# A change to a kernel

A Trainium2 kernel in Tile. Each change is traced through the code before it is run; then its result is given, and at the end why.

## The inputs

From the reference program:

~~~python
D_MODEL = 1024
BATCH = 1
SEQ = 1024
DEPTH = 1
GRID_W = 64
N_HEADS = 8
HEAD_DIM = 64
ATTN_W = N_HEADS * HEAD_DIM
NA_WIN_H = 8
NA_WIN_W = 16
SSM_W = 512
SSM_GROUP = 16
SSM_GROUPS = SSM_W // SSM_GROUP
SSM_STATE = 64
N_DIR = 2
DT_MIN = 1e-3
DT_MAX = 1e-1
LAMBDA_RE_MAX = -1e-4
N_BRANCH = 2
IN_COLS = 3 * ATTN_W + SSM_W + N_BRANCH * D_MODEL
D_FF = 2816
PLE_DIM = 256
RMS_EPS = 1e-6
kernel_name = "hybrid_natten_s5_macaron_block"
~~~

The reference program's inputs, by name, type and shape:

~~~text
x: float32 [1, 1024, 1024]
p: float32 [1, 1, 1024, 256]
ffn1_norm: float32 [1, 1024]
ffn1_w_gate: float32 [1, 1024, 2816]
ffn1_w_up: float32 [1, 1024, 2816]
ffn1_w_down: float32 [1, 2816, 1024]
mix_norm: float32 [1, 1024]
w_in: float32 [1, 1024, 4096]
na_rpb: float32 [1, 8, 15, 31]
ssm_lam_re: float32 [1, 2, 32, 64]
ssm_lam_im: float32 [1, 2, 32, 64]
ssm_log_dt: float32 [1, 2, 32]
ssm_b_re: float32 [1, 2, 32, 64, 16]
ssm_b_im: float32 [1, 2, 32, 64, 16]
ssm_c_re: float32 [1, 2, 32, 16, 64]
ssm_c_im: float32 [1, 2, 32, 16, 64]
ssm_d: float32 [1, 512]
ssm_glu_w: float32 [1, 512, 512]
ssm_glu_b: float32 [1, 512]
w_attn_out: float32 [1, 512, 1024]
w_ssm_out: float32 [1, 512, 1024]
w_out: float32 [1, 1024, 1024]
ffn2_norm: float32 [1, 1024]
ffn2_w_gate: float32 [1, 1024, 2816]
ffn2_w_up: float32 [1, 1024, 2816]
ffn2_w_down: float32 [1, 2816, 1024]
ple_norm: float32 [1, 1024]
ple_w_gate: float32 [1, 1024, 1024]
ple_w_proj: float32 [1, 256, 1024]
final_norm: float32 [1024]
~~~

## The kernel

This version passes the check below. Parts that the changes do not touch are left out, as marked.

~~~python
import math
from contextlib import ExitStack, nullcontext
import concourse.bass as bass
import concourse.tile as tile
from concourse import mybir
from concourse._compat import with_exitstack
F32 = mybir.dt.float32
F32R = mybir.dt.float32r
I32 = mybir.dt.int32
AF = mybir.ActivationFunctionType
ALU = mybir.AluOpType
PSUM = bass.MemoryType.PSUM
DRAM = bass.MemoryType.DRAM
P = 128
SEQ = 1024
HT = 512
NF = 22
NK = 8
NH = 8
GRID = 64
L = 8
NCH = SEQ // L
NPAIR = 16
NPD = 32
XP = 2 * (NCH + 1)
XR = NPAIR * XP
# ... lines 27 to 33 stand in the diff
def encoder_block(ctx, tc, I, out):
    nc = tc.nc
    V, A, G, T = nc.vector, nc.scalar, nc.gpsimd, nc.tensor
    sb = ctx.enter_context(tc.tile_pool(name="sb", bufs=1))
    ps = ctx.enter_context(tc.tile_pool(name="ps", bufs=8, space=PSUM))
    dr = ctx.enter_context(tc.tile_pool(name="dr", bufs=1, space=DRAM))
    def const(name, shape, cols=16):
        n = math.prod(shape[1:])
        t = sb.tile([shape[0], -(-n // cols) * cols], F32, name=name)[:, 0:n]
        if len(shape) == 2:
            return t
        dims = " ".join("abcd"[:len(shape) - 1])
        return t.rearrange(f"p ({dims}) -> p {dims}", **dict(zip("bcd", shape[2:])))
    def tl(tag, bufs, shape, dt=F32, name=None):
        return sb.tile(shape, dt, tag=tag, bufs=bufs, name=name or tag)
# ... lines 49 to 52 left out
    def at(kind, shape, dt, name):
        pool, tag, bufs = cur[kind]
        return pool.tile(list(shape), dt, tag=tag, bufs=bufs, name=name)
    def tst(name="st"):
        return at("st", [P, 1024], F32, name)
    def tw(name, shape=(P, 1024), dt=F32R):
        return at("w", shape, dt, name)
    def thid(name, shape=(P, HT), dt=F32R):
        return at("hid", shape, dt, name)
    def tmp(name, shape=(P, HT), dt=F32):
        return at("tmp", shape, dt, name)
    def tmq(name, shape=(P, HT)):
        return at("tmp", shape, F32, name)
    def bank(name):
        return ps.tile([P, HT], F32, tag="ps", name=name)
    def dtile(name, shape):
        return dr.tile(list(shape), F32, name=name)
    gains = const("gains", [P, 5, NK])
    nc.scalar.dma_start(gains, I["gains"])
    V.tensor_scalar(gains, gains, -0.5, None, ALU.mult)
    ones = const("ones", [P, P])
    V.memset(ones, 1.0 / SEQ)
    eps = const("eps", [P, 2])
    dummy = eps[:, 1:2]
    eps = eps[:, 0:1]
    V.memset(eps, 1.0e-6)
    A.activation(dummy, eps, AF.Copy)
    ident = const("ident", [P, P])
    glub = const("glub", [P, 4], 64)
    h_d = dtile("h_d", [P, NK * SEQ])
    u_d = dtile("u_d", [NPD, P, NCH])
# ... lines 84 to 90 stand in the diff
    y2_d = dtile("y2_d", [512, SEQ])
    f_d = dtile("f_d", [NPAIR, P, 512])
    e_d = dtile("e_d", [NPD, P, 384])
    side = {"gen": None, "wait": 0}
    def start(gen):
        side["gen"], side["wait"] = gen, next(gen, None)
        if side["wait"] is None:
            side["gen"] = None
    def tick():
        if side["gen"] is None:
            return
        side["wait"] -= 1
        if side["wait"] <= 0:
            gen, side["gen"] = side["gen"], None
            w = next(gen, None)
            if w is not None:
                side["gen"], side["wait"] = gen, w
# ... lines 108 to 110 left out
    def drain():
        gen, side["gen"] = side["gen"], None
        if gen is not None:
            for _ in gen:
                pass
    def split(hi, lo, src, eng=V):
        A.copy(hi, src)
        return eng.tensor_tensor(lo, src, hi.bitcast(F32), ALU.subtract)
    def ksl(k):
        return slice(k * P, (k + 1) * P)
    def loadw2(src, eng=V):
        st = tst("wst")
        nc.sync.dma_start(st, src)
        hi, lo = tw("wh"), tw("wl")
        split(hi, lo, st, eng)
        return hi, lo
    def loadw(src, eng=V):
        hi, lo = loadw2(src, eng)
        return [(hi[:, ksl(k)], lo[:, ksl(k)]) for k in range(NK)]
    def loadh(src, st_kind="tmp", w_kind="w", eng=V):
        res = []
        for i in range(2):
            st = at(st_kind, [P, HT], F32, "wsh")
            nc.sync.dma_start(st, src[:, i * HT:(i + 1) * HT])
            hi, lo = at(w_kind, [P, HT], F32R, "whh"), at(w_kind, [P, HT], F32R, "whl")
            split(hi, lo, st, eng)
            res += [(hi[:, ksl(k)], lo[:, ksl(k)]) for k in range(4)]
        return res
    def mm3(o, w, x, first, last, more=False):
        (wh, wl), (xh, xl) = w, x
        T.matmul(o, lhsT=wh, rhs=xh, start=first, stop=False, skip_group_check=more)
        T.matmul(o, lhsT=wh, rhs=xl, start=False, stop=False, skip_group_check=more)
        T.matmul(o, lhsT=wl, rhs=xh, start=False, stop=last, skip_group_check=more)
    def hsl(t):
        return slice(t * HT, (t + 1) * HT)
# ... lines 146 to 154 left out
        A.activation(r, m, AF.Abs_reciprocal_sqrt, bias=eps)
# ... lines 156 to 158 left out
    class Norm:
# ... lines 160 to 162 left out
        def add(self, j, eng=V):
            if self.acc is None:
                self.acc = thid("acc", [P, self.n], F32) if self.a0 is None else self.a0
# ... lines 166 to 170 left out
        def square(self, j, eng):
# ... lines 172 to 176 left out
            self.more.append(sq)
        def bring(self, j, last):
# ... lines 179 to 182 left out
            T.matmul(self.acc, lhsT=ones, rhs=sq, start=self.rest is None, stop=last)
            self.rest = sq
        def stat(self, r=None, summed=False):
            if summed:
                m = self.acc
            else:
                m = bank("ms")[:, 0:self.n]
                sums = [self.acc] + self.more
                for i, sq in enumerate(sums):
                    T.matmul(m, lhsT=ones, rhs=sq, start=i == 0, stop=i == len(sums) - 1)
            q = tmq("rq", [P, self.n])
            r = thid("rs", [P, self.n], F32) if r is None else r
            rstd(m, r, q)
            self.r = r
        def apply(self, gi, res, every):
            for j in range(NK):
# ... lines 199 to 203 left out
                res.append((hi, lo))
# ... lines 205 to 223 left out
    def after(n, fn):
        def gen():
            yield n
            fn()
        return gen()
# ... lines 229 to 234 left out
    class Seven:
        def __init__(self, h, gi, up=None):
# ... lines 237 to 239 left out
            if self.plain:
                self.sq = [thid("sq", dt=F32) for _ in range(NK)]
                self.blk = [[None] * 4 for _ in range(2)]
                for n in (1, 3, 0, 2):
                    for g in range(2):
                        self.blk[g][n] = at("hid", [P, HT], F32, "wblk")
                self.acc, self.rs, self.q = ([up.tile([P, HT], F32, name=n + str(t)) for t in range(2)] for n in ("acc", "rs", "q"))
                self.xg = [[tw("xg", [P, HT], F32) for _ in range(NK)], [tmp("xg") for _ in range(NK)]]
                return
            self.blk = [[at("hid", [P, HT], F32, "wblk") for _ in range(4)] for _ in range(2)]
            self.lo = [tx("wl") for _ in range(4)]
            self.nn = [Norm(h, t, thid("acc", dt=F32), thid("rs", dt=F32)) for t in range(2)]
            self.a21 = [(tx("xh"), tx("xl")) for _ in range(4)]
        def gain(self, j, t):
            A.activation(self.xg[t][j], self.h[j][t], AF.Copy, scale=gains[:, self.gi, j:j + 1])
# ... lines 255 to 258 left out
        def stat(self, t):
            m = bank("ms")
            T.matmul(m, lhsT=ones, rhs=self.acc[t], start=True, stop=True)
            rstd(m, self.rs[t], self.q[t])
        def scale(self, j, t):
            V.tensor_tensor(self.h[j][t], self.xg[t][j], self.rs[t], ALU.mult)
        def early(self):
# ... lines 266 to 270 left out
            for j in range(NK):
                self.scale(j, 0)
# ... lines 273 to 320 left out
        A.activation(blk[i], blk[i], AF.Copy, scale=-1.0)
        G.dma_start(blk[i], src, accum_op=ALU.add)
    def b_operand(blk, i, src=None):
        b11, b12, b21, b22 = blk
        if src is None and i in (2, 3, 6):
# ... lines 326 to 328 left out
        hi, lo = tw("wh", [P, HT]), tw("wl", [P, HT])
        mark["ins"] = split(hi, lo, (b21, b11, b11, b11, b22, b12, b11)[i]).ins
        if src is not None and i in (1, 2, 3):
# ... lines 332 to 337 left out
    class Ffn:
# ... lines 339 to 410 left out
        def combine(self, p, x, s1, s2, s4):
# ... lines 412 to 417 left out
            V.tensor_tensor(x["21"], x["11"], x["21"], ALU.subtract)
            self.out(p, "s3", x["21"])
        def evac_c(self, c, g, o):
            x = self.hid.setdefault(0, {})
            if g == 0:
                x[c] = tmp("c" + c)
# ... lines 424 to 428 left out
            else:
                self.combine(0, x, tmp("s1"), tmp("s2"), tmp("s4"))
        def evac_plain(self, c, g, o):
            x, r = self.hid.setdefault(0, {}), self.seven.rs[int(c[0]) - 1]
            if g == 0:
                x[c] = tmp("c" + c)
# ... lines 435 to 441 left out
        def evac_a(self, p, i, g):
# ... lines 443 to 446 left out
            if i in (0, 2, 3):
                c, a = (("11", "Z"), None, ("22", "Y"), ("12", "X"))[i]
                z[c] = tmp("c" + c)
                A.copy(z[c], o[a])
# ... lines 451 to 454 left out
            if g == 0:
                if c == "21":
                    z[c] = tmp("c21")
# ... lines 458 to 464 left out
        def load(self, item):
            if item[0] == "C":
                return
            if item[0] == "A":
                _, p, i, g = item
# ... lines 470 to 472 left out
            _, i, j = item
            raw = self.kept[i, j] = tmp("araw")
            if i < 4:
                n = (2, 0, 1, 3)[i]
                blk = self.blocks.setdefault(("d", j), [None] * 4)
                blk[n] = at("hid", [P, HT], F32, "wblk")
# ... lines 479 to 482 left out
        def prep(self, item):
            if item[0] == "C":
                _, c, g = item
                if c in ("11", "12") and not self.seven.plain:
                    for n in ((0, 2) if c == "11" else (1, 3)):
                        if ("C", g, n) in self.made:
                            continue
                        hi, lo = tw("wh", [P, HT]), self.seven.lo[n + g] if n in (0, 2) else tw("wl", [P, HT])
# ... lines 491 to 493 left out
            if item[0] == "A":
                _, p, i, g = item
                while self.stage < (1 if i < 2 else 2, 3)[p > 1]:
# ... lines 497 to 499 left out
            _, i, j = item
            raw = self.kept.pop((i, j))
            hi, lo = at("tmp", [P, HT], F32R, "ah"), at("tmp", [P, HT], F32R, "al")
            split(hi, lo, raw)
            self.made[item] = (hi, lo), b_operand(self.blocks["d", j], i)
        def need(self, *names):
            for name in names:
                while len(self.ops[name]) < 4:
                    force()
        def run_c(self, c, g):
            o = bank("gu"[g] + c)
            for half, (a, n) in enumerate((("a" + c[0] + "1", int(c[1]) - 1), ("a" + c[0] + "2", int(c[1]) + 1))):
                self.need(a)
                hi, lo = self.made["C", g, n]
                for k in range(4):
                    mm3(o, (hi[:, ksl(k)], lo[:, ksl(k)]), self.ops[a][k], half == 0 and k == 0, half == 1 and k == 3)
# ... lines 516 to 518 left out
        def run_plain(self, c):
            xg = self.seven.xg[int(c[0]) - 1]
            os_ = [bank(n + c) for n in "gu"]
            for k in range(NK):
                n = int(c[1]) - 1 + 2 * (k // 4)
                for g in range(2):
                    T.matmul(os_[g], lhsT=self.blocks[0][g][n][:, ksl(k % 4)], rhs=xg[k], start=k == 0, stop=k == NK - 1)
# ... lines 526 to 534 left out
        def run_a(self, item):
            _, p, i, g = item
            hi, lo = self.made.pop(item)
# ... lines 538 to 541 left out
            for k in range(4):
                mm3(o[ACC7[i]], (hi[:, ksl(k)], lo[:, ksl(k)]), self.ops[A7[i]][k], NEW7[i] and k == 0, k == 3, not NEW7[i])
# ... lines 544 to 546 left out
        def run_b(self, i, j, q):
# ... lines 548 to 552 left out
            mm3(o[ACC7[i], q], (hi[:, ksl(q)], lo[:, ksl(q)]), a, NEW7[i] and j == 0, j == NP2 - 1, not NEW7[i])
# ... lines 554 to 560 left out
        def run(self):
# ... lines 562 to 565 left out
            for n, item in enumerate(items):
                while nl < min(len(items), n + self.lb + 1):
                    self.load(items[nl])
                    nl += 1
                while np_ < min(len(items), n + self.la + 1 if n > (7 if self.seven.plain else 4) else 8):
# ... lines 571 to 573 left out
                if item[0] == "C" and self.seven.plain:
# ... lines 575 to 577 left out
                    continue
                if item[0] == "C":
                    self.run_c(*item[1:])
                    continue
# ... lines 582 to 585 left out
                if item == ("A", 2, 1, 0) and self.seven.plain:
                    self.combine(0, self.hid[0], tmp("s1"), tmp("s2"), tmp("s4"))
                if item[0] == "A":
                    self.run_a(item)
                    continue
                _, i, j = item
# ... lines 592 to 596 left out
                elif j == NP2 - 1:
                    for q in range(4):
                        for jj in range(NP2 - 4, NP2):
                            self.run_b(i, jj, q)
                if i == 4 and j == NP2 - 1:
                    self.t0_done()
    gen = {}
    vecs = []
    def c32(name):
        if not vecs:
            big = tmp("pvec", [P, 16, NPD])
# ... lines 608 to 614 stand in the diff
        V.tensor_scalar(x, x, -87.3, 88.0, ALU.max, ALU.min)
        V.tensor_scalar(k, x, 1.4426950408889634, None, ALU.mult)
        V.tensor_scalar(k, k, 12582912.0, None, ALU.add)
        yield 2
        V.tensor_scalar(k, k, -12582912.0, None, ALU.add)
        V.scalar_tensor_tensor(r, k, -0.693359375, x, ALU.mult, ALU.add)
        V.scalar_tensor_tensor(r, k, 2.12194440054690583e-4, r, ALU.mult, ALU.add)
        V.tensor_scalar(q, r, 1.0 / 40320.0, None, ALU.mult)
        for n in range(7, 0, -1):
            V.scalar_tensor_tensor(q, q, 1.0 / math.factorial(n), r, ALU.add, ALU.mult)
            if n in (5, 2):
# ... lines 626 to 630 left out
    def gen_params():
        prm = gconst("prm", [P, 3, NPD])
        nc.sync.dma_start(prm, I["ssm_p"])
        nc.sync.dma_start(ident, I["ident"])
        nc.sync.dma_start(glub, I["glub"])
# ... lines 636 to 661 left out
        hpi = gconst("hpi", [P, 1])
# ... lines 663 to 665 left out
        A.activation(s2, y, AF.Sin, scale=0.5)
        A.activation(c2, y, AF.Sin, scale=0.5, bias=hpi)
# ... lines 668 to 672 left out
        pw = pools["g"].tile([P, (L + 1) * 2 * NPD], F32, tag="em", bufs=1, name="pw").rearrange("p (n r g) -> p n r g", r=2, g=NPD)
# ... lines 674 to 689 left out
        fr, fi = gconst("fr", [P, NPD]), gconst("fi", [P, NPD])
# ... lines 691 to 696 left out
        V.tensor_tensor(fi, fi, t1, ALU.subtract)
        V.tensor_tensor(fi, fi, den, ALU.mult)
        yield 2
        tq = tmp("tq", [P, 4, NPD])
        n = 1
        while n < L:
            a0, a1 = pw[:, 1:n + 1, 0], pw[:, 1:n + 1, 1]
            b0 = pw[:, n:n + 1, 0].broadcast_to([P, n, NPD])
            b1 = pw[:, n:n + 1, 1].broadcast_to([P, n, NPD])
            d0, d1 = pw[:, n + 1:2 * n + 1, 0], pw[:, n + 1:2 * n + 1, 1]
            tt = tq[:, 0:n]
            V.tensor_tensor(d0, a0, b0, ALU.mult)
            V.tensor_tensor(tt, a1, b1, ALU.mult)
            V.tensor_tensor(d0, d0, tt, ALU.subtract)
            V.tensor_tensor(d1, a0, b1, ALU.mult)
            V.tensor_tensor(tt, a1, b0, ALU.mult)
            V.tensor_tensor(d1, d1, tt, ALU.add)
            n *= 2
            yield 2
        pg = gconst("pg", [P, 2, NPD, L])
        pe = gconst("pe", [P, 2, NPD, L + 1])
        w0 = pw[:, 0:1, 0, 0:1]
        for ri in range(2):
            for d in range(2):
                for tab, m, up_ in ((pe, L + 1, d == 0), (pg, L, d == 1)):
                    src = bass.AP(tensor=w0.tensor, offset=w0.offset + ri * NPD + d + (0 if up_ else (m - 1) * 2 * NPD),
                                  ap=[list(w0.ap[0]), [2, NPAIR], [2 * NPD if up_ else -2 * NPD, m]])
                    G.tensor_copy(tab[:, ri, d::2], src)
        rho = const("rho", [P, 2, 2, NPD])
        for r in range(2):
            V.tensor_copy(rho[:, 0, r], pw[:, L, 0])
        V.tensor_copy(rho[:, 1, 0], pw[:, L, 1])
        V.tensor_scalar(rho[:, 1, 1], pw[:, L, 1], -1.0, None, ALU.mult)
        gen.update(fr=fr, fi=fi, pg=pg, pe=pe, rho=rho)
        dk = gconst("dk", [32, NPAIR])
        dm = gconst("dm", [32, 16])
# ... lines 733 to 738 stand in the diff
            bcs[pr] = pools["g"].tile([P, 6, 2, 16], F32, tag="bc", bufs=1, name="bc")
            nc.sync.dma_start(bcs[pr], I["ssm_bc"][pr])
    def gen_pair(pr):
        pd = slice(2 * pr, 2 * pr + 2)
        bc = bcs.pop(pr)
        bb = pools["g"].tile([P, 3, 2, 16], F32, tag="bb", bufs=1, name="bb")
        t16 = pools["g"].tile([P, 2, 2, 16], F32, tag="t16", bufs=1, name="t16")
        def fb(ap):
            return ap[:, pd].unsqueeze(1).broadcast_to([P, 2, 2]).unsqueeze(3).broadcast_to([P, 2, 2, 16])
        G.tensor_scalar(bc[:, 1:4], bc[:, 1:4], -1.0, None, ALU.mult)
        G.tensor_tensor(bb[:, 1:3], fb(gen["fr"]), bc[:, 4:6], ALU.mult)
        G.tensor_tensor(t16, fb(gen["fi"]), bc[:, 3:5], ALU.mult)
        G.tensor_tensor(bb[:, 1:3], bb[:, 1:3], t16, ALU.add)
        G.tensor_scalar(bb[:, 0], bb[:, 2], -1.0, None, ALU.mult)
        gm = pools["g"].tile([P, 2, 2, L, 16], F32, tag="gm", bufs=1, name="gm")
        em = pools["g"].tile([P, 2, 2, L + 1, 16], F32, tag="em", bufs=1, name="em")
        tv = tmp("tv", [P, 2, 2, L, 16])
        tg = pools["g"].tile([P, 2, 2, L + 1, 16], F32, tag="tg", bufs=1, name="tg")
        def cmul(o, t, k, n, m, c0):
            def pb(ri):
                return gen[k][:, ri, pd].unsqueeze(1).broadcast_to([P, 2, 2, n]).unsqueeze(4).broadcast_to([P, 2, 2, n, 16])
            def ib(c):
                return m[:, c:c + 2].unsqueeze(3).broadcast_to([P, 2, 2, n, 16])
            first, second = c0
            G.tensor_tensor(o, pb(0), ib(first), ALU.mult)
            G.tensor_tensor(t, pb(1), ib(second), ALU.mult)
            G.tensor_tensor(o, o, t, ALU.add)
        cmul(gm, tv, "pg", L, bb, (1, 0))
        cmul(em, tg, "pe", L + 1, bc, (0, 1))
        load_bc(pr + 1)
        for g in range(2):
            ev = em[g * 64:(g + 1) * 64].rearrange("p r d n o -> p r (d n o)")[:, :, 16:16 + 2 * P]
            nc.sync.dma_start(e_d[2 * pr + g].rearrange("(r p) c -> p r c", r=2)[:, :, P:3 * P], ev)
        bd = pools["g"].tile([P, 2, 2, 32], F32, tag="bd", bufs=1, name="bd")
        G.memset(bd, 0.0)
        G.tensor_copy(bd[0:64, :, :, 0:16], bb[0:64, 1:3])
        G.tensor_copy(bd[64:128, :, :, 16:32], bb[64:128, 1:3])
        return lambda: gen_pair_products(pr, gm, em, bd)
    def gen_pair_products(pr, gm, em, bd):
        tp = bank("tp")
        for d in range(2):
            for ri in range(2):
                T.transpose(tp[:, (2 * d + ri) * P:(2 * d + ri + 1) * P],
                            gm[:, ri, d].rearrange("p s i -> p (s i)"), ident)
        fm = tmp("fm")
        for d in range(2):
            A.copy(fm[:, d * 256:(d + 1) * 256].rearrange("p (g r q) -> p g r q", g=2, r=2),
                   tp[:, d * 256:(d + 1) * 256].rearrange("p (r g q) -> p g r q", g=2, r=2))
        nc.scalar.dma_start(f_d[pr], fm)
        kp = bank("kp")
        for d, (o, lag) in enumerate(((128, 0), (0, 1))):
            for ri in range(2):
                T.matmul(kp[0:32, o:o + P], lhsT=bd[:, ri, d],
                         rhs=em[:, ri, d, lag:lag + L].rearrange("p n o -> p (n o)"),
                         start=(ri == 0), stop=(ri == 1))
        ka = pools["g"].tile([32, 240], F32, tag="ka", bufs=1, name="ka")
        A.copy(ka[:, 0:128], kp[0:32, 0:128])
        A.copy(ka[:, 128:240], kp[0:32, 144:256])
        V.tensor_tensor(ka[:, 112:128], ka[:, 112:128], kp[0:32, 128:144], ALU.add)
        V.scalar_tensor_tensor(ka[:, 112:128], gen["dm"], gen["dk"][:, pr:pr + 1], ka[:, 112:128], ALU.mult, ALU.add)
        for g in range(2):
            k0 = ka[g * 16:(g + 1) * 16, (L - 1) * 16:(L - 1) * 16 + 1]
            lags = bass.AP(tensor=k0.tensor, offset=k0.offset, ap=[list(k0.ap[0]), [-16, L], [1, P]])
            nc.sync.dma_start(e_d[2 * pr + g].rearrange("(s i) c -> i s c", s=L)[:, :, 0:P], lags)
    f_cm = tc.tile_pool(name="f1", bufs=1)
    fp = f_cm.__enter__()
    cur.update(tmp=(fp, "m", 18), w=(fp, "w", 12))
    up_cm = tc.tile_pool(name="up", bufs=1)
# ... lines 807 to 810 left out
    def load_x(j, t):
        nc.sync.dma_start(h[j][t], I["xT"][ksl(j), hsl(t)])
    s7 = Seven(h, 0, up)
    def gen_all():
        while "g" not in pools:
            yield 1
        yield from gen_params()
        load_bc(0)
        yield 10
        for pr in range(NPAIR):
            fin = gen_pair(pr)
# ... lines 822 to 831 stand in the diff
        load_x(j, 0)
        if j < 2:
            ffn.load_first(0, 2 * j * P, 2 * (j + 1) * P)
        elif j == 3:
            ffn.load_first(2)
    ffn.load_first(1)
    ffn.load_first(3)
    for j in range(NK):
        load_x(j, 1)
    for j in range(NK):
        s7.gain(j, 0)
        s7.add(j, 0)
    pools = {}
    def begun():
        order_cm.__exit__(None, None, None)
        up_cm.__exit__(None, None, None)
        pools["gp"] = tc.tile_pool(name="gp", bufs=1)
        pools["g"] = pools["gp"].__enter__()
# ... lines 850 to 852 left out
    drain()
    pools["gp"].__exit__(None, None, None)
    f_cm.__exit__(None, None, None)
    win = I["win"]
    ap_cm = tc.tile_pool(name="ap", bufs=1, reuse_waits="tile")
    ap_ = ap_cm.__enter__()
    cur.update(st=(ap_, "st", 3), w=(ap_, "w", 12), tmp=(ap_, "tmp", 4))
# ... lines 860 to 868 left out
    def xap(off, dims):
        return bass.AP(tensor=xten, offset=xoff + off, ap=[list(xps)] + [list(d) for d in dims])
    Xv = X.rearrange("p (r g n) -> p r g n", r=2, g=NPAIR)
    def load_u(pr):
        ut = thid("ut", [P, 2, NCH], F32)
        nc.sync.dma_start(ut, u_d[2 * pr:2 * pr + 2].rearrange("g p c -> p g c"))
        return ut
    def inject_load(pr):
        fm = thid("fmi", [P, HT], F32)
        nc.sync.dma_start(fm, f_d[pr])
        return load_u(pr), fm
    def inject(pr, ut, fm):
        o = bank("inj")
        for g in range(2):
            for d in range(2):
                T.matmul(o[:, (2 * g + d) * NCH:(2 * g + d + 1) * NCH], lhsT=fm[:, (2 * d + g) * P:(2 * d + g + 1) * P],
                         rhs=ut[:, g], start=True, stop=True)
        for g in range(2):
            for r in range(2):
                dst = Xv[g * 64:(g + 1) * 64, r, pr, 1:1 + 2 * NCH]
                src = o[r * 64:(r + 1) * 64, g * 256:(g + 1) * 256]
                if g == r:
                    A.copy(dst, src)
                else:
                    V.tensor_copy(dst, src)
    rho4 = gen["rho"].rearrange("p k r (g d) -> p k (r g) d", d=2)
    sc = const("sc", [P, 2, 2 * NPAIR, 2])
    s0 = sc[:, 0:1, 0:1, 0:1]
    cross = bass.AP(tensor=s0.tensor, offset=s0.offset + 6 * NPAIR,
                    ap=[list(s0.ap[0]), [-2 * NPAIR, 2], [1, 2 * NPAIR]])
    cross1 = sc[:, 0].rearrange("p (r g) d -> p r (g d)", r=2)
    scan = {"c": 0}
    def scan_steps(n):
        for c in range(scan["c"], min(scan["c"] + n, NCH)):
            x0, x1 = (xap(o, [[XP, 2 * NPAIR], [257 - 2 * o, 2]]) for o in (c, c + 1))
            both = xap(c, [[0, 2], [XP, 2 * NPAIR], [257 - 2 * c, 2]])
            G.tensor_tensor(sc, both, rho4, ALU.mult)
            G.tensor_tensor(cross1, cross1, cross, ALU.add)
            G.tensor_tensor(x1, sc[:, 0], x1, ALU.add)
            scan["c"] = c + 1
    def ssm_out(pr):
        ms = []
        for g in range(2):
            em = thid("emi", [P, 4, NCH], F32)
            nc.sync.dma_start(em[:, 0:3].rearrange("p a b -> p (a b)"), e_d[2 * pr + g])
            nc.sync.dma_start(em[:, 3], u_d[2 * pr + g])
            ms.append(em)
        xs = tw("xs", [P, 2, 2, NCH], F32)
        for g in range(2):
            for r in range(2):
                s0 = Xv[g * 64:(g + 1) * 64, r, pr, 0:1]
                both = bass.AP(tensor=s0.tensor, offset=s0.offset, ap=[list(s0.ap[0]), [NCH + 2, 2], [1, NCH]])
                (A.copy if g == r else V.tensor_copy)(xs[r * 64:(r + 1) * 64, g], both)
        def go():
            o = bank("yo")
            for g in range(2):
                oo = o[:, g * NCH:(g + 1) * NCH]
                T.matmul(oo, lhsT=ms[g][:, 0], rhs=ms[g][:, 3], start=True, stop=False)
                for d in range(2):
                    T.matmul(oo, lhsT=ms[g][:, 1 + d], rhs=xs[:, g, d], start=False, stop=(d == 1))
            ys = tmp("ys", [P, 2, NCH])
# ... lines 930 to 999 stand in the diff
        nk = 12 * n
        qv = q[:, rb * HT + cb * P:rb * HT + (cb + 1) * P]
        def kv(kt):
            return kt.rearrange("p (r c) -> p r c", c=GRID)[:, 4 * rb:4 * rb + 12, KC0[cb]:KC0[cb] + n]
        s3 = bank("s")[:, 0:nk].rearrange("p (r c) -> p r c", c=n)
# ... lines 1005 to 1017 stand in the diff
        tp = bank("pt")
        for g in range(3):
            T.transpose(tp[0:kp, ksl(g)], sm[:, g * kp:(g + 1) * kp], ident)
        ph = thid("pth", [P, 384])
        pl = thid("ptl", [P, 384])
        A.copy(ph[0:kp], tp[0:kp, 0:384])
        V.tensor_tensor(pl[0:kp], tp[0:kp, 0:384], ph[0:kp].bitcast(F32), ALU.subtract)
        return ph, pl
    def attn_values(hd, rb, cb, O, ph, pl):
# ... lines 1027 to 1035 stand in the diff
            A.copy(ol[0:64], O[64:128])
            V.tensor_tensor(ot[0:64].rearrange("p (r b c) -> p b r c", r=8, b=4),
                            O[0:64].rearrange("p (b r c) -> p b r c", b=4, r=8),
                            ol[0:64].rearrange("p (b r c) -> p b r c", b=4, r=8), ALU.add)
            nc.scalar.dma_start(o_d[hd * 64:(hd + 1) * 64, hsl(rb)], ot[0:64])
    ydr = y_d.rearrange("g (t o) c -> g o t c", o=16)
    glu = {}
    def glu_load(m):
        yt = tst("yt")
        yv = yt.rearrange("p (t c) -> p t c", t=L)
        for g in range(8):
            nc.sync.dma_start(yv[g * 16:(g + 1) * 16], ydr[8 * m + g])
        yg = tw("yg", dt=F32)
        A.activation(yg, yt, AF.Gelu_apprx_tanh)
        glu[m] = yg
    def glu_split(t):
        glu["x"] = []
        for m in range(4):
            hi, lo = thid("yh"), thid("yl")
            split(hi, lo, glu[m][:, hsl(t)])
            glu["x"].append((hi, lo))
    def glu_w(m):
        st = tmp("wgs")
        nc.sync.dma_start(st, I["wglu"][m])
        hi, lo = thid("wgh"), thid("wgl")
        split(hi, lo, st)
        glu.setdefault("w", []).append((hi, lo))
    def glu_out(m, t):
        o = bank("glu")
        wm = glu["w"][m]
        for k in range(4):
            mm3(o, (wm[0][:, ksl(k)], wm[1][:, ksl(k)]), glu["x"][k], k == 0, k == 3)
        sg = tmp("sg")
        A.activation(sg, o, AF.Sigmoid, bias=glub[:, m:m + 1])
        V.tensor_tensor(sg, sg, glu[m][:, hsl(t)], ALU.mult)
        nc.scalar.dma_start(y2_d[ksl(m), hsl(t)], sg)
    stored = set()
    def mixer_side():
        yield from u_second(14, 1)
        yield 8
        for r in range(2):
            V.memset(Xv[:, r, :, 0:1], 0.0)
            V.memset(Xv[:, r, :, XP - 1:XP], 0.0)
        ld = {}
        for pr in range(NPAIR):
            if pr in (0, 8):
                while pr // 4 not in stored:
                    yield 1
                yield 8
                ld[pr] = inject_load(pr)
                yield 8
            if pr % 8 < 7:
# ... lines 1088 to 1114 stand in the diff
            if 0 <= j - 5 < n:
                hd, rb, cb = units[j - 5]
                if cb == 0:
                    O[hd, rb] = bank("O")
                attn_values(hd, rb, cb, O[hd, rb], *pts.pop(j - 5))
                if rb == 1 and hd + 1 < NH:
                    load_v(hd + 1, cb)
            scan_steps(2)
            if j >= SO:
                p = j - SO
                if p == 0:
                    scan_steps(NCH)
                if p < NPAIR:
                    so[p] = ssm_out(p)
                if 0 <= p - 3 < NPAIR:
                    so.pop(p - 3)()
# ... lines 1131 to 1144 left out
    def gate_tile(w, m, t):
        o = proj(w, t, "gt")
        gs = tmp("gs")
        A.copy(gs, o)
        nc.sync.dma_start(g_d[m, :, hsl(t)], gs)
    for m0 in range(0, 4, 2):
        W = [(loadw if m0 else lambda src: loadh(src, "hid", "hid"))(win[12 + m0 + i]) for i in range(2)]
        Wx = [loadw(win[16]), loadw(win[17])] if m0 == 0 else []
        su = [tst("su"), tst("su")]
        for t in range(2):
            for i in range(2):
                o = proj(W[i], t, "sin")
                A.copy(su[i].rearrange("p (s c) -> p c s", s=L)[:, t * 64:(t + 1) * 64, :],
                       o.rearrange("p (c s) -> p c s", s=L))
            for i, w in enumerate(Wx):
                gate_tile(w, i, t)
        for i in range(2):
            for g in range(8):
                nc.sync.dma_start(u_d[8 * (m0 + i) + g].rearrange("(s i) c -> i s c", s=L),
                                  su[i][g * 16:(g + 1) * 16].rearrange("i (s c) -> i s c", s=L))
            stored.add(m0 + i)
    Wv = [loadw2(I["wv"][i]) for i in range(4)]
    for tt in range(NK):
        o = bank("v")
        t, c0 = tt // 4, (tt % 4) * P
        for k in range(NK):
            wh, wl = (w[:, hsl(k % 2)] for w in Wv[k // 2])
            xh, xl = (x[:, c0:c0 + P] for x in u[t][k])
            T.matmul(o, lhsT=xh, rhs=wh, start=(k == 0), stop=False)
# ... lines 1174 to 1182 stand in the diff
            for k in range(0, 4, 2):
                st = tst("br")
                nc.sync.dma_start(st.rearrange("p (k c) -> p k c", k=2),
                                  o_d[k * P:(k + 2) * P, hsl(t)].rearrange("(k p) c -> p k c", p=P))
                for i in range(2):
                    hi, lo = tx("bh"), tx("bl")
                    split(hi, lo, st[:, hsl(i)])
                    res.append((hi, lo))
            return res
        for k in range(4):
            st = tmp("br")
            hi, lo = tx("bh"), tx("bl")
            nc.sync.dma_start(st.rearrange("p (s c) -> p s c", s=L),
                              y2_d[ksl(k)].rearrange("p (s c) -> p s c", s=L)[:, :, t * 64:(t + 1) * 64])
            sv = st.rearrange("p (s c) -> p c s", s=L)
            hv, lv = (x.rearrange("p (c s) -> p c s", s=L) for x in (hi, lo))
            split(hv, lv, sv)
            res.append((hi, lo))
        return res
    def load_was(m):
        st = tst("wst")
        nc.sync.dma_start(st, I["was"][m])
        res = []
        for i in range(2):
            hi, lo = tx("wh"), tx("wl")
# ... lines 1208 to 1225 stand in the diff
    drain()
    oy = [[load_br(0, 0)], []]
    W0 = [load_was(0)]
    W0.append(load_was(1))
    oy[0].append(load_br(0, 1))
    for i in range(2):
        gate_tile(W[i], 14 + i, 1)
    for b in range(2):
        oy[1].append(load_br(1, b))
    ap_cm.__exit__(None, None, None)
    lp = ctx.enter_context(tc.tile_pool(name="lt", bufs=1, reuse_waits="tile"))
    cur.update(tmp=(lp, "m", 17), w=(lp, "w", 20))
# ... lines 1238 to 1251 left out
    def branches(W, todo):
        for i, t, b in todo:
# ... lines 1254 to 1257 left out
    def gates(m, t):
        gts = []
        for b in range(2):
            gt = tmp("gt")
            nc.sync.dma_start(gt, g_d[8 * b + m, :, hsl(t)])
            A.activation(gt, gt, AF.Sigmoid)
            gts.append(gt)
        return gts
    def gated(gts, m, i, t):
        mg[m, t] = thid("mg", dt=F32)
        with tc.high_priority(offset=PRI):
            for b, gt in enumerate(gts):
                V.tensor_tensor(gt, banks.pop((i, t, b)), gt, ALU.mult)
            V.tensor_tensor(mg[m, t], gts[0], gts[1], ALU.add)
    def out_place(n, j):
        return I["wout"][j + (n // 2) * 4][:, (n % 2) * HT:(n % 2 + 1) * HT]
    def out_load(n):
        for j in range(4):
            blk[j][n] = at("hid", [P, HT], F32, "wblk")
            nc.sync.dma_start(blk[j][n], out_place(n, j))
    def out_left(i, j):
        a, b, c, d = (mg.get((m, t)) for t in range(2) for m in (j, 4 + j))
        def s1():
            ss[j] = thid("ss", dt=F32)
            V.tensor_tensor(ss[j], c, d, ALU.add)
        def s2():
            V.tensor_tensor(ss[j], ss[j], a, ALU.subtract)
            V.tensor_tensor(c, a, c, ALU.subtract)
        def s4():
            V.tensor_tensor(b, b, ss[j], ALU.subtract)
        return (b, a, ss.get(j), ss.get(j), b, c, d)[i], {1: s1, 2: s2, 3: s4}.get(i)
    def out_prep(i, j):
        src, then = out_left(i, j)
        left = tmp("ah", dt=F32R), tmp("al", dt=F32R)
        split(*left, src)
# ... lines 1293 to 1295 left out
    def out_run(i, j):
        a, (hi, lo) = made.pop((i, j))
        for q in range(4):
            if NEW7[i] and j == 0:
                acc[ACC7[i], q] = bank("d" + ACC7[i].lower())
            mm3(acc[ACC7[i], q], (hi[:, ksl(q)], lo[:, ksl(q)]), a, NEW7[i] and j == 0, j == 3, not NEW7[i])
# ... lines 1302 to 1309 left out
    blk = [[None] * 4 for _ in range(4)]
    steps = [(i, j) for i in range(7) for j in range(4)]
    LA = 6
    for m0 in range(0, NK, 2):
        W, Wn = Wn, []
        if m0 == 0:
            Wn = [loadh(I["was"][2 + i]) for i in range(2)]
            branches(W, [(i, t, 0) for t in range(2) for i in range(2)])
        for t in range(2):
            for i in range(2):
                if t == 1 and 0 < m0 < NK - 2:
                    Wn.append(loadh(I["was"][m0 + 2 + i]))
# ... lines 1322 to 1324 left out
            if m0 == NK - 2 and t == 0:
                for s_ in steps[:LA]:
                    out_prep(*s_)
# ... lines 1328 to 1331 left out
    for n_, (i, j) in enumerate(steps):
        if n_ == 4:
            s7 = Seven(h, 2)
            ffn = Ffn(s7, I["wg2"], I["wu2"], I["wd2"], a2_d, load_h2, done, t0_done2, (8, 11))
# ... lines 1336 to 1345 left out
    drain()
    W, phl, wpp = {}, {}, []
    def ple_w(*ms):
        for m in ms:
            W[m] = loadh(I["wpg"][m])
    def ple_ahead():
        ple_w(0)
        for k in range(2):
            st = tmp("pst")
            nc.sync.dma_start(st, I["pT"][ksl(k), hsl(0)])
            phl[k, 0] = (tx("pph"), tx("ppl"))
            split(*phl[k, 0], st)
        wpp.append(loadh(I["wpp"][0], w_kind="hid"))
# ... lines 1359 to 1362 left out
    drain()
# ... lines 1364 to 1366 left out
    class Fin(Norm):
        def __init__(self, part):
# ... lines 1369 to 1372 left out
            self.osl = slice(t * HT + c0, t * HT + c1)
    fin = [Fin(i) for i in range(3)]
    def products(m, part):
        t, c0, c1 = parts[part] if part < 3 else (1, 0, HT)
        n = c1 - c0
        a, b = bank("pg")[:, 0:n], bank("pp")[:, 0:n]
# ... lines 1379 to 1384 left out
        return a, b, tmp("ps", [P, n]), h[m][t][:, c0:c1]
# ... lines 1386 to 1388 left out
    def scaled(m, hm):
        A.activation(hm, hm, AF.Copy, scale=gains[:, 4, m:m + 1])
# ... lines 1391 to 1398 left out
    def finish(part, js=range(0, NK, 2)):
# ... lines 1400 to 1402 left out
        for j in js:
            V.tensor_tensor(hv[:, j:j + 2], hv[:, j:j + 2], f.r.unsqueeze(1).broadcast_to([P, 2, f.n]), ALU.mult)
# ... lines 1405 to 1408 left out
    def end():
        start(after(9, fin[1].stat))
        six = products(6, 2)
        drain()
# ... lines 1413 to 1430 left out
    for n, (m, part) in enumerate(steps):
        ple_w(*ahead.get(n, ()))
        if n == 0:
            for k in range(2):
                st = tmp("pst")
# ... lines 1436 to 1440 left out
        if (m, part) == (3, 0):
            drain()
        if m == NK - 1 and part == 0:
            start(after(14, first_out))
    drain()
# ... lines 1446 to 1466 left out
    d["win"] = tiles(w_in)
# ... lines 1468 to 1520 left out
~~~

## The check

Each version is built for the chip and then run in the instruction-level simulator with its race detector on. The run must end, and the outputs must be finite and agree with the reference within bounds. A version can fail by a data race, a semaphore race, a deadlock, NaN or inf, wrong values, a read of memory that it has not written, or a refusal by the build. The simulator fills memory that was never written with NaN and refuses most reads of bytes that still belong to an earlier tile. Tile gives a tile its slot at its first write; tiles of one tag take their slots in the order in which the code first writes them, while other ready work may be reordered; a deadlock over slots is found when the kernel is built.

## Change 1, to the kernel above

~~~diff
--- before.py
+++ after.py
@@ -27,7 +27,10 @@
 KC0 = (0, 8, 24, 40)
 KNC = (24, 32, 32, 24)
 KVAR = (0, 1, 1, 2)
-KF0 = (8, 0, 0, 0)
+TN = (24, 32, 24)
+TF0 = (8, 0, 0)
+TOFF = (0, 288, 672)
+TABS = 960
 NEG = -1.0e30
 PRI = 300
 @with_exitstack
@@ -84,7 +87,10 @@
     a1_d = dtile("a1_d", [NF // 2, 7, P, HT])
     a2_d = dtile("a2_d", [NF // 2, 7, P, HT])
     h2_d = dtile("h2_d", [P, NK * SEQ])
-    v_d = dtile("v_d", [SEQ, 512])
+    v_d = dtile("v_d", [SEQ, 1024])
+    q_d = dtile("q_d", [4, 2, P, SEQ])
+    k_d = dtile("k_d", [4, 2, P, SEQ])
+    t_d = dtile("t_d", [2 * NH, P, TABS])
     o_d = dtile("o_d", [512, SEQ])
     g_d = dtile("g_d", [16, P, SEQ])
     y_d = dtile("y_d", [NPD, P, NCH])
@@ -608,7 +614,7 @@
             vecs.extend(big[:, i] for i in range(16))
         return vecs.pop()
     def gconst(name, shape):
-        return pools["g"].tile(list(shape), F32, name="g_" + name)
+        return pools["g"].tile(list(shape), F32, tag=name, bufs=1, name="g_" + name)
     def exp_parts(x, nm):
         k, r, q = c32(nm + "k"), c32(nm + "r"), c32(nm + "q")
         ki = c32(nm + "i").bitcast(I32)
@@ -733,6 +739,21 @@
         nc.sync.dma_start(dk, I["ssm_d"])
         nc.sync.dma_start(dm, I["dmask"])
         gen.update(dk=dk, dm=dm)
+    def load_bias(b):
+        e0 = 4 - 4 * (b % 2)
+        bt = pools["g"].tile([P, 12, 32], F32, tag="tg", bufs=1, name="bt")
+        nc.sync.dma_start(bt.rearrange("p r c -> p (r c)"), I["rpbw"][b // 2, :, e0 * 32:(e0 + 12) * 32])
+        return bt
+    def gen_tabs(b, bt):
+        rb = b % 2
+        row = pools["g"].tile([P, 12, 32], F32, tag="em", bufs=1, name="row")
+        G.tensor_tensor(row, bt, gen["rowm"][:, rb].unsqueeze(2).broadcast_to([P, 12, 32]), ALU.add)
+        for v in range(3):
+            n, f0 = TN[v], TF0[v]
+            tb = pools["g"].tile([P, 12 * n], F32, tag=("gm", "pg", "pe")[v], bufs=1, name="to")
+            G.tensor_tensor(tb.rearrange("p (r c) -> p r c", c=n), row[:, :, f0:f0 + n],
+                            gen["colm"][:, v, f0:f0 + n].unsqueeze(1).broadcast_to([P, 12, n]), ALU.add)
+            nc.sync.dma_start(t_d[b, :, TOFF[v]:TOFF[v] + 12 * n], tb)
     bcs = {}
     def load_bc(pr):
         if pr < NPAIR:
@@ -822,10 +843,21 @@
             yield 25 if pr < NPAIR - 2 else 40
             fin()
             yield 4
+        rowm = gconst("rowm", [P, 2, 12])
+        colm = gconst("colm", [P, 3, 32])
+        nc.sync.dma_start(rowm, I["rowm"])
+        nc.sync.dma_start(colm, I["colm"])
+        gen.update(rowm=rowm, colm=colm)
+        for b in range(2 * NH):
+            bt = load_bias(b)
+            yield 4
+            gen_tabs(b, bt)
+            yield 4
     def store_h(m, t):
         nc.scalar.dma_start(h_d[:, (2 * m + t) * HT:(2 * m + t + 1) * HT], h[m][t])
     u, done, u_first, u_second = halves(h, 1, store_h)
     def t0_done():
+        drain()
         start(u_first())
     ffn = Ffn(s7, I["wg1"], I["wu1"], I["wd1"], a1_d, load_x, done, t0_done, (4, 7))
     for j in range(NK):
@@ -930,70 +962,51 @@
             A.copy(ys, o[:, 0:2 * NCH].rearrange("p (g c) -> p g c", g=2))
             nc.scalar.dma_start(y_d[2 * pr:2 * pr + 2].rearrange("g p c -> p g c"), ys)
         return go
-    rowm = const("rowm", [P, 2, 12])
-    colm = const("colm", [P, 3, 32])
-    nc.sync.dma_start(rowm, I["rowm"])
-    nc.sync.dma_start(colm, I["colm"])
     vdr = v_d.rearrange("(r c) d -> r c d", c=GRID)
     qkv = {}
     vld, tabs = {}, {}
+    ready = set()
     def qk_proj(hp, wq, wk):
-        qs, kh, kl = [], [], []
         for t in range(2):
             o = proj(wq, t, "q")
-            for i in range(2):
-                if t == 0:
-                    qs.append(tw("qs"))
-                src = o[i * 64:(i + 1) * 64].rearrange("p (r b c) -> p r b c", r=8, b=4)
-                hs, ls = slice(i * 64, (i + 1) * 64), slice((1 - i) * 64, (2 - i) * 64)
-                def view(sl):
-                    return qs[i][sl, hsl(t)].rearrange("p (b r c) -> p r b c", b=4, r=8)
-                A.copy(view(hs), src)
-                V.tensor_tensor(view(ls), src, view(hs).bitcast(F32), ALU.subtract)
+            hi, lo = tmp("qh", dt=F32R), tmp("ql", dt=F32R)
+            def view(x):
+                return x.rearrange("p (b r c) -> p r b c", b=4, r=8)
+            src = o.rearrange("p (r b c) -> p r b c", r=8, b=4)
+            A.copy(view(hi), src)
+            V.tensor_tensor(view(lo), src, view(hi).bitcast(F32), ALU.subtract)
+            for i, x in enumerate((hi, lo)):
+                nc.scalar.dma_start(q_d[hp, i, :, hsl(t)], x.bitcast(F32))
         for t in range(2):
             o = proj(wk, t, "k")
-            for i in range(2):
-                if t == 0:
-                    kh.append(tw("kh"))
-                    kl.append(tw("kl"))
-                hs, ls = slice(i * 64, (i + 1) * 64), slice((1 - i) * 64, (2 - i) * 64)
-                A.activation(kh[i][hs, hsl(t)], o[hs], AF.Copy, scale=0.125)
-                A.activation(kh[i][ls, hsl(t)], o[hs], AF.Copy, scale=0.125)
-                for s_ in (hs, ls):
-                    V.scalar_tensor_tensor(kl[i][s_, hsl(t)], o[hs], 0.125, kh[i][hs, hsl(t)].bitcast(F32),
-                                           ALU.mult, ALU.subtract)
+            hi, lo = tmp("kh", dt=F32R), tmp("kl", dt=F32R)
+            A.activation(hi, o, AF.Copy, scale=0.125)
+            V.scalar_tensor_tensor(lo, o, 0.125, hi.bitcast(F32), ALU.mult, ALU.subtract)
+            for i, x in enumerate((hi, lo)):
+                nc.scalar.dma_start(k_d[hp, i, :, hsl(t)], x.bitcast(F32))
+        ready.update((2 * hp, 2 * hp + 1))
+    def load_qk(hd):
+        hp, ds = hd // 2, slice((hd % 2) * 64, (hd % 2 + 1) * 64)
+        qs, kh, kl = tw("qs"), tw("kh"), tw("kl")
         for i in range(2):
-            qkv[2 * hp + i] = (qs[i], kh[i], kl[i])
+            hs = slice(i * 64, (i + 1) * 64)
+            nc.sync.dma_start(qs[hs].bitcast(F32), q_d[hp, i, ds])
+            nc.sync.dma_start(kh[hs].bitcast(F32), k_d[hp, 0, ds])
+            nc.sync.dma_start(kl[hs].bitcast(F32), k_d[hp, 1, ds])
+        qkv[hd] = (qs, kh, kl)
     def load_v(hd, cb):
         n = 4 * KNC[cb]
-        vf = tmp("vf", [P, 4, 64])
+        hl = thid("vhl", [P, 4, 2 * 64])
         for g in range(4):
-            nc.sync.dma_start(vf[0:n, g],
-                              vdr[4 * g:4 * g + 4, KC0[cb]:KC0[cb] + KNC[cb], hd * 64:(hd + 1) * 64])
-        hl = thid("vhl", [P, 4, 2, 64])
-        A.copy(hl[0:n, :, 0], vf[0:n])
-        V.tensor_tensor(hl[0:n, :, 1], vf[0:n], hl[0:n, :, 0].bitcast(F32), ALU.subtract)
+            nc.sync.dma_start(hl[0:n, g].bitcast(F32),
+                              vdr[4 * g:4 * g + 4, KC0[cb]:KC0[cb] + KNC[cb], hd * 128:(hd + 1) * 128])
         vld[hd, cb] = hl
-    bts = {}
-    def load_bias(b):
+    def load_tabs(b):
         if b < 2 * NH:
-            e0 = 4 - 4 * (b % 2)
-            bts[b] = ap_.tile([P, 12, 32], F32, tag="bt", bufs=1, name="bt")
-            nc.sync.dma_start(bts[b].rearrange("p r c -> p (r c)"), I["rpbw"][b // 2, :, e0 * 32:(e0 + 12) * 32])
-    def make_tabs(hd, rb):
-        b = 2 * hd + rb
-        row = tmp("row", [P, 12, 32])
-        V.tensor_tensor(row, bts.pop(b),
-                        rowm[:, rb].unsqueeze(2).broadcast_to([P, 12, 32]), ALU.add)
-        load_bias(b + 1)
-        res = []
-        for v in range(3):
-            n, f0 = (24, 32, 24)[v], (8, 0, 0)[v]
-            tb = ap_.tile([P, 12, 32], F32, tag="tb", bufs=3, name="tb")
-            V.tensor_tensor(tb[:, :, 0:n], row[:, :, f0:f0 + n],
-                            colm[:, v, f0:f0 + n].unsqueeze(1).broadcast_to([P, 12, n]), ALU.add)
-            res.append(tb)
-        tabs[hd, rb] = res
+            for v in range(3):
+                n = 12 * TN[v]
+                tabs[b, v] = ap_.tile([P, 384], F32, tag="tb", bufs=4, name="tb")[:, 0:n]
+                nc.sync.dma_start(tabs[b, v], t_d[b, :, TOFF[v]:TOFF[v] + n])
     def attn_scores(hd, rb, cb):
         q, kh, kl = qkv[hd]
         n = KNC[cb]
@@ -1005,13 +1018,15 @@
         T.matmul(s3, lhsT=qv, rhs=kv(kh), start=True, stop=False)
         T.matmul(s3, lhsT=qv, rhs=kv(kl), start=False, stop=True)
         sm = thid("sm", [P, 384], F32)[:, 0:nk]
+        v = KVAR[cb]
+        tab = tabs[2 * hd + rb, v]
         st = ap_.tile([P, 4], F32, tag="stat", bufs=4, name="stat")
         V.tensor_tensor_reduce(out=sm.rearrange("p (r c) -> p r c", c=n), in0=s3,
-                               in1=tabs[hd, rb][KVAR[cb]][:, :, 0:n], scale=-1.0, scalar=3.0e38,
+                               in1=tab.rearrange("p (r c) -> p r c", c=n), scale=-1.0, scalar=3.0e38,
                                op0=ALU.add, op1=ALU.min, accum_out=st[:, 0:1])
         A.activation(sm, sm, AF.Exp, bias=st[:, 0:1], scale=-1.0, accum_out=st[:, 1:2])
         V.reciprocal(st[:, 2:3], st[:, 1:2])
-        A.activation(sm, sm, AF.Copy, scale=st[:, 2:3])
+        V.tensor_scalar(sm, sm, st[:, 2:3], None, ALU.mult)
         return sm
     def attn_turn(cb, sm):
         kp = 4 * KNC[cb]
@@ -1027,9 +1042,9 @@
         kp = 4 * KNC[cb]
         hl = vld[hd, cb]
         for g in range(3):
-            T.matmul(O[:, ksl(cb)], lhsT=hl[0:kp, rb + g].rearrange("p h d -> p (h d)"), rhs=ph[0:kp, ksl(g)], start=(g == 0), stop=False,
+            T.matmul(O[:, ksl(cb)], lhsT=hl[0:kp, rb + g], rhs=ph[0:kp, ksl(g)], start=(g == 0), stop=False,
                      skip_group_check=True)
-            T.matmul(O[0:64, ksl(cb)], lhsT=hl[0:kp, rb + g, 0], rhs=pl[0:kp, ksl(g)], start=False, stop=(g == 2),
+            T.matmul(O[0:64, ksl(cb)], lhsT=hl[0:kp, rb + g, 0:64], rhs=pl[0:kp, ksl(g)], start=False, stop=(g == 2),
                      skip_group_check=True)
         if cb == 3:
             ot, ol = tmp("ot"), tmp("ol")
@@ -1088,27 +1103,32 @@
                 ld[pr + 1] = inject_load(pr + 1)
             inject(pr, *ld.pop(pr))
             yield 3
-        while 0 not in qkv:
+        while 0 not in ready:
             scan_steps(1)
             yield 1
         units = [(hd, rb, cb) for hd in range(NH) for rb in range(2) for cb in range(4)]
         n = len(units)
         for cb in range(4):
             load_v(0, cb)
-        load_bias(0)
-        make_tabs(0, 0)
-        scan_steps(4)
-        yield 6
+        load_tabs(0)
+        load_qk(0)
+        for _ in range(5):
+            scan_steps(1)
+            yield 2
         sms, pts, O = {}, {}, {}
         so = {}
         SO = 48
         for j in range(n + 6):
             if j < n:
                 hd, rb, cb = units[j]
-                while hd not in qkv:
+                while hd not in ready:
                     yield 1
-                if cb == 0 and j > 0:
-                    make_tabs(hd, rb)
+                if hd not in qkv:
+                    load_qk(hd)
+                if rb == 0 and cb == 2 and hd + 1 in ready:
+                    load_qk(hd + 1)
+                if cb == 0:
+                    load_tabs(2 * hd + rb + 1)
                 sms[j] = attn_scores(hd, rb, cb)
             if 0 <= j - 3 < n:
                 pts[j - 3] = attn_turn(units[j - 3][2], sms.pop(j - 3))
@@ -1174,9 +1194,12 @@
             T.matmul(o, lhsT=xh, rhs=wl, start=False, stop=False)
             T.matmul(o, lhsT=xl, rhs=wh, start=False, stop=(k == NK - 1))
             tick()
-        vs = tmp("vs")
-        A.copy(vs, o)
-        nc.scalar.dma_start(v_d[tt * P:(tt + 1) * P, :], vs)
+        vs = at("st", [P, 1024], F32R, "vs")
+        vv = vs.rearrange("p (h a d) -> p h a d", h=NH, a=2)
+        ov = o.rearrange("p (h d) -> p h d", h=NH)
+        A.copy(vv[:, :, 0], ov)
+        V.tensor_tensor(vv[:, :, 1], ov, vv[:, :, 0].bitcast(F32), ALU.subtract)
+        nc.scalar.dma_start(v_d[tt * P:(tt + 1) * P, :], vs.bitcast(F32))
     def load_br(t, b):
         res = []
         if b == 0:
@@ -1208,18 +1231,22 @@
             split(hi, lo, st[:, hsl(i)])
             res += [(hi[:, ksl(k)], lo[:, ksl(k)]) for k in range(4)]
         return res
-    gm = 2
-    for hp in range(4):
-        wq, wk = loadw(win[hp]), loadw(win[4 + hp])
-        w = loadw(win[16 + gm])
-        qk_proj(hp, wq, wk)
-        n = 2 if hp < 3 else 6
-        for i in range(n):
-            wn = loadw(win[17 + gm]) if i < n - 1 else None
-            for t in range(2):
-                gate_tile(w, gm, t)
-            gm += 1
-            w = wn
+    todo = [("qk", 0), ("g", 2), ("qk", 1), ("g", 3), ("g", 4), ("qk", 2), ("g", 5), ("g", 6), ("qk", 3)]
+    todo += [("g", m) for m in range(7, 14)]
+    def task_w(n):
+        if n < len(todo):
+            kind, m = todo[n]
+            return [loadw(win[x]) for x in ((m, 4 + m) if kind == "qk" else (16 + m,))]
+    wn = task_w(0)
+    for n, (kind, m) in enumerate(todo):
+        w, wn = wn, None
+        if kind == "qk":
+            wn = task_w(n + 1)
+            qk_proj(m, *w)
+            continue
+        wn = task_w(n + 1)
+        for t in range(2):
+            gate_tile(w[0], m, t)
     W = [loadw(win[16 + m]) for m in (14, 15)]
     for i in range(2):
         gate_tile(W[i], 14 + i, 0)
~~~

### Trace

1. Inventory, in diff order.
- Constants: `KF0` goes; `TN`, `TF0`, `TOFF`, `TABS` come.
- DRAM: `v_d` doubles to 1024 columns; `q_d`, `k_d`, `t_d` are new.
- `gconst` gets `tag=name, bufs=1`.
- `load_bias`/`gen_tabs` use g-pool tags `tg`, `em`, `gm`, `pg`, `pe`.
- `gen_all` loads `rowm`, `colm` and builds 16 tables; `t0_done` drains first.
- `qk_proj` writes halves to DRAM through tag `tmp`; `load_qk` takes three `w` tiles; `load_v` loads split V by DMA; `load_tabs` uses `tb`, bufs 4.
- `attn_scores`: new `tab` view, scaling moved to Vector. `attn_values`: new `hl` indexing.
- `mixer_side`: `ready`, prefetches. V store: tag `st`. Main loop: `todo`/`task_w`.

2. Table offsets. 12·24 = 288, 12·32 = 384, 12·24 = 288. Starts are 0, 288, 672, end 960 = `TABS`. The last access, b = 15, v = 2, covers 672:960. The old code took `row[:, :, f0:f0+n]` with f0 (8,0,0) and `colm[:, v, f0:f0+n]`; the new code takes the same slices in the same addition order. `KVAR` maps cb 0..3 to v 0,1,1,2, whose widths 24,32,32,24 equal `KNC`. Shapes agree.

3. Do the g-pool tags fit the borrowed tiles? `bt` and `row` are 384 floats; `tg` and `em` are 2·2·9·16 = 576. v=0 puts 288 in `gm` (512), v=1 puts 384 in `pg` (2·32·8 = 512), v=2 puts 288 in `pe` (576). No slot grows. `rowm` and `colm` (96 and 384 bytes) leave `sb` constants of 128 and 384 bytes, so that phase does not grow materially.

4. Does a one-slot tag lock up? `pg` and `pe` were last read by `cmul` in `gen_pair(15)`, earlier in code than the first `gen_tabs`. `gm` and `em` of pair 15 are last read by `fin()`, also earlier. For b=0: `load_bias(0)` takes `tg`, `row` takes `em`, and three outputs are stored. For b=1: `bt` needs the old `bt`, whose sole reader was the addition into `row`; `row` needs the three additions done; each output waits for its store. Every release lies behind, none ahead.

5. Can `t0_done` lose or re-enter the side generator? It is called from `run`, after the products, not from `gen_all`. `drain` clears `side["gen"]` and exhausts it; `start(u_first())` follows, so tables cannot be dropped. If pairs were still pending, `fin()` would take banks `tp` and `kp` while accumulators live. At about 30 ticks per pair that is some 500 ticks; the tick lines of `run_a` and `run_b` are left out. The table work uses no bank. The printed lines do not show that the drain meets pending pairs.

6. Are operands legal? The table additions are fp32 on GpSimd with SBUF operands, no PSUM. In `attn_scores` `in0` is PSUM and `in1` SBUF, so one PSUM tensor input. The replaced scaling is Vector `tensor_scalar` with an SBUF [P,1] scalar. `qk_proj` reads one bank per instruction and writes SBUF.

7. DMA dtypes. As the Trainium skill's page "DMA: Bandwidth & Descriptors" says, a float32r destination always casts, and casts need the GpSimd queue. Each new F32R destination is bitcast: `qs[hs].bitcast(F32)`, `hl[0:n, g].bitcast(F32)`; the sources are F32 DRAM tiles and stores of F32R tiles use `.bitcast(F32)`. No cast arises. Could the builder refuse an F32R matmul operand whose last writer was an F32 DMA? The Trainium skill does not say. The values themselves were written as F32R before storage, so they carry no excess precision. This stays a residual risk.

8. Q and K values. Old head i held hi in half i and lo in the other half, with K duplicated in both halves. New `qs` holds `q_d[hp,0,ds]` (hi) in 0:64 and `q_d[hp,1,ds]` (lo) in 64:128; kh and kl are duplicated likewise. The contraction sums the same four products. Head 5: hp = 2, ds = 64:128, the second head of the pair. Columns `hsl(t)` keep the (b r c) order that `qv` slices by `rb*HT + cb*P`. All 128 partitions and 1024 columns are written before `ready.update`.

9. V. A row holds h·128 + a·64 + d. `load_v` takes `hd*128:(hd+1)*128`, so columns 0:64 are hi and 64:128 lo, as `hl[0:kp, rb + g]` and `0:64` need. For cb 0, n = 96 partitions are written and kp = 96 read. The V loop writes all eight row blocks before `qk_proj(0)`, and `while 0 not in ready` holds the loads until after it in code order, so Tile records the DRAM dependence.

10. `tb` slots. `load_tabs(0)` takes three; at j=0 `load_tabs(1)` takes the fourth, and (1,1) needs (0,0) released, whose reader is scores cb 0, later in code. Is that a cycle? Those scores need (0,0), `qkv[0]`, a bank, `sm` and a `stat` slot, none behind (1,1) in tag order. (1,2) needs another release, (0,1), after cb 1 and 2. Other tags may be scheduled past the blocked DMA, so it resolves. Middle, j=28: unit (3,1,0) loads b=8 before scores of b=7, same pattern. Last, (7,1): b=16 is skipped by `if b < 2 * NH`.

11. `w` slots, 12. Main: ("qk",0) holds 4 + 2 for the next; ("g",2) holds 2 + 4; never above 6. Side: head hd plus hd+1 from cb 2 holds 6. Sum 12. Late, from j=48, `xs` adds up to four, with main at 4: at j=50 head 6, head 7, xs0, xs1 and main make 12, and xs2 exceeds. It waits for a release; `so.pop(0)()` at j=51 reads xs0 and nothing after xs2, and the gate matmuls also free tiles. xs3 waits likewise. No loop closes. The old code had 6 attention tiles there too.

12. `ready` logic. Head 1 is ready with head 0; for head 2, if `hd + 1 in ready` fails at j=10, the fallback `if hd not in qkv` loads it after the wait loop. `ready` is filled even if `qkv` is not, so no endless yield. The store tile `vs` uses one `st` slot of three and is released by its own DMA. `todo` covers gates 2..13 and qk 0..3, once each; 14 and 15 follow as before.

13. Weighing. Layouts, offsets and slot order agree. The riskiest new access is the F32 DMA into tiles that feed F32R matmuls, made cast-free by `.bitcast(F32)`; acceptance by the builder is the open part. Next is the `tb` prefetch, resolved by the scores that need nothing behind it. The forecast is a pass, with refusal or slot deadlock as the likeliest alternatives.

Verdict before the run: it passes the check (chance of passing: 75 in 100).

### Result

The version passed the check. It also gave the right result on a Trainium2 chip.

## Why change 1 passed

A near version produced NaN or inf:

~~~text
NonfiniteError: t_d_83 has 36864 nan elements, 100%
~~~

From that version to this one:

~~~diff
--- before.py
+++ after.py
@@ -851,11 +851,12 @@
         for b in range(2 * NH):
             bt = load_bias(b)
-            yield 6
+            yield 4
             gen_tabs(b, bt)
-            yield 6
+            yield 4
     def store_h(m, t):
         nc.scalar.dma_start(h_d[:, (2 * m + t) * HT:(2 * m + t + 1) * HT], h[m][t])
     u, done, u_first, u_second = halves(h, 1, store_h)
     def t0_done():
+        drain()
         start(u_first())
     ffn = Ffn(s7, I["wg1"], I["wu1"], I["wd1"], a1_d, load_x, done, t0_done, (4, 7))
~~~

The easiest place to break is the handover in `t0_done`. `start(gen)` overwrites `side["gen"]`, so a table generator still suspended there is lost and its later stores are never emitted.

The new `drain()` runs first. If a generator is still suspended there, it takes it and exhausts it with `for _ in gen`, so all 16 passes of `for b in range(2 * NH)` have emitted their three stores into `t_d` before `start(u_first())`. This rule comes from the code.

The near version lacked that line and yielded 6 + 6 = 12 ticks per table, 192 in all, against 4 + 4 = 8, 128 in all. Its message gives 36864 NaN elements at 100%. 36864 = 128 · 288, the size of one v = 0 or v = 2 slice read by `load_tabs`. That slice was wholly unwritten, and the simulator fills unwritten memory with NaN.

The message names neither the table nor the reading instruction; a v = 0 slice of the first dropped table is likely. The shorter yields alone, and the drain alone, are not run. The drain makes completeness independent of the tick count, while the shorter yields let the generator finish sooner, so that the drain may find nothing left to do.

The trace in hindsight. The forecast was right. Step 5 named the safeguard: `drain` exhausts a generator still pending before `start(u_first())`, "so tables cannot be dropped". The near run shows what happens otherwise.



Step 5 left open whether pairs could still be pending at the drain, because tick lines are left out. Step 7 left open whether the builder accepts F32 DMAs into tiles that feed F32R matmuls. The pass settles that acceptance, and the chip run gave right results too. It also settles that no slot cycle exists in `tb` or `w` for this build. Whether pairs were pending is still not shown. Step 13 ranked the DMA dtype as the riskiest access and did not list the generator handover.

To carry over. When a change appends work to a background generator whose results are read later, check at each place that starts another generator whether the first is exhausted or overwritten, rather than relying on tick counts.
